# A change to a kernel

A Trainium2 kernel in raw Bass. Each change is traced through the code before it is run; then its result is given, and at the end why.

## The inputs

From the reference program:

~~~python
D_MODEL = 1024
BATCH = 1
SEQ = 512
DEPTH = 1
DEC_BATCH = 1
DEC_SEQ = 1024
PAST_LEN = 128
HEAD_DIM = 64
N_Q_A = 8
N_KV_A = 2
GROUP_A = N_Q_A // N_KV_A
N_HEADS_B = 8
WIDTH_A = N_Q_A * HEAD_DIM
WIDTH_B = N_HEADS_B * HEAD_DIM
MIX_WIDTH = WIDTH_A + WIDTH_B
KV_WIDTH_A = N_KV_A * HEAD_DIM
IN_PROJ_WIDTH = WIDTH_A + 2 * KV_WIDTH_A + 3 * WIDTH_B
Q_BLOCK = 128
GRID_W = 64
ROPE_AXIS_DIM = HEAD_DIM // 2
ROPE_THETA = 10000.0
NA_KH = 8
NA_KW = 16
D_FF = 2816
CONV_W = 3
PLE_DIM = 256
EPS = 1e-6
kernel_name = "hymba_gqa_natten_convffn_ple_encoder"
_drawn_inputs = setup_inputs
def setup_inputs(seed: int = 0) -> dict:
    key = jax.random.key(seed)
    ks = jax.random.split(key, 24)
    f32 = jnp.float32
    def nrm(k, shape, scale):
        return jax.random.normal(k, shape, f32) * scale
    def gain(k, shape):
        return 1.0 + 0.05 * jax.random.normal(k, shape, f32)
    return {
        "x_prompt": nrm(ks[0], (BATCH, SEQ, D_MODEL), 1.0),
        "x_sample": nrm(ks[1], (DEC_BATCH, DEC_SEQ, D_MODEL), 1.0),
        "p_prompt": nrm(ks[2], (DEPTH, BATCH, SEQ, PLE_DIM), 1.0),
        "p_sample": nrm(ks[3], (DEPTH, DEC_BATCH, DEC_SEQ, PLE_DIM), 1.0),
        "attn_norm": gain(ks[4], (DEPTH, D_MODEL)),
        "w_in": nrm(ks[5], (DEPTH, D_MODEL, IN_PROJ_WIDTH), D_MODEL ** -0.5),
        "q_norm_a": gain(ks[6], (DEPTH, HEAD_DIM)),
        "k_norm_a": gain(ks[7], (DEPTH, HEAD_DIM)),
        "rpb_b": nrm(ks[8], (DEPTH, N_HEADS_B, 2 * NA_KH - 1, 2 * NA_KW - 1), 0.1),
        "out_norm_a": gain(ks[9], (DEPTH, WIDTH_A)),
        "out_norm_b": gain(ks[10], (DEPTH, WIDTH_B)),
        "w_out": nrm(ks[11], (DEPTH, MIX_WIDTH, D_MODEL), MIX_WIDTH ** -0.5),
        "ffn_norm": gain(ks[12], (DEPTH, D_MODEL)),
        "w_up": nrm(ks[13], (DEPTH, D_MODEL, 2 * D_FF), D_MODEL ** -0.5),
        "conv_w": nrm(ks[14], (DEPTH, CONV_W, 2 * D_FF), CONV_W ** -0.5),
        "conv_b": nrm(ks[15], (DEPTH, 2 * D_FF), 0.02),
        "w_down": nrm(ks[16], (DEPTH, D_FF, D_MODEL), D_FF ** -0.5),
        "ple_norm": gain(ks[17], (DEPTH, D_MODEL)),
        "w_ple_gate": nrm(ks[18], (DEPTH, D_MODEL, D_MODEL), D_MODEL ** -0.5),
        "w_ple": nrm(ks[19], (DEPTH, PLE_DIM, D_MODEL), PLE_DIM ** -0.5),
        "final_norm": gain(ks[20], (D_MODEL,)),
    }
def setup_inputs(seed=0):
    import zlib
    import numpy as np
    out = dict(_drawn_inputs(seed))
    spreads = {}
    factors = {'conv_b': 4.965, 'ple_norm': 21.724}
    for name, (base, spread) in spreads.items():
        noise = np.random.default_rng([zlib.crc32(name.encode()), seed]).standard_normal(out[name].shape)
        drawn = base * np.exp(spread * noise) if base else spread * noise
        out[name] = __import__('jax').numpy.asarray(drawn.astype(out[name].dtype))
    for name, factor in factors.items():
        out[name] = (out[name] * factor).astype(out[name].dtype)
    return out
~~~

## The kernel

This version passes the check below. Parts that the changes do not touch are left out, as marked.

~~~python
from contextlib import ExitStack
import numpy as np
import concourse.bass as bass
from concourse import mybir
F32 = mybir.dt.float32
F32R = mybir.dt.float32r
ALU = mybir.AluOpType
ACT = mybir.ActivationFunctionType
AXX = mybir.AxisListType.X
P = 128
D = 1024
KT = D // P
TP, TS = 512, 1024
T = TP + TS
GT = 512
G = T // GT
# ... lines 17 to 19 left out
FF = 2816
NJ = FF // P
PLE = 256
# ... lines 23 to 62 left out
def build(nc, a):
    ctx = ExitStack()
    with ctx:
        def sem(name):
            return ctx.enter_context(nc.semaphore(name))
        base = ((nc.sbuf_base + 31) // 32) * 32
        KB = 1024
# ... lines 70 to 116 left out
        xst = c("xst", [KT, GT])
        sqx = c("sqx", [4, GT])
        oal, obl = over("oal", slots[0], [T]), over("obl", slots[1], [T])
        oq, oql, oqh = over("oq", late, [T], F32), over("oql", late, [T]), over("oqh", late, [T], F32R, 6 * KB)
        qsq, qsl = over("qsq", late, [2, GT], F32, 12 * KB), over("qsl", late, [2, GT], F32R, 12 * KB)
        mask_in, mask_r = over("mask_in", late, [T], F32, 16 * KB), over("mask_r", late, [T], F32R, 16 * KB)
# ... lines 123 to 126 left out
        qstd = c("qstd", [2, GT])
        qn = c("qn", [2, GT])
        qt = c("qt", [2, GT])
        obh = c("obh", [T], F32R)
        qs = c("qs", [G, GT])
        qsh = nc.alloc_sbuf_tensor_at("qsh", [P, 2, GT], F32R, offset=c.at)
        accx = c("accx", [2, GT])
# ... lines 134 to 138 left out
        QS, KH, KL = ({"A": [x, y], "B": [z, y]} for x, y, z in ((QA0, Q1, QB0), (KHA0, KH1, KHB0), (KLA0, KL1, KLB0)))
        value_home = c.at
        VA = [nc.alloc_sbuf_tensor_at(f"VA{s}", [P, T // P, DH], F32, offset=value_home + 3 * KB * s) for s in range(2)]
        c = Region(value_home + 12 * KB)
        probs_home = c.at
        PA = c("PA", [2, TS // P, 2 * P])
# ... lines 145 to 150 stand in the diff
        TR = c("TR", [TAB_ROWS, TAB_COLS])
        assert c.at <= H0 - 24 * KB, (c.at, H0)
        c = Region(X0)
        vraw = c("vraw", [T])
        acc_o = [c("acc_a", [T]), c("acc_b", [T])]
        sqo = c("sqo", [GT])
        osum = c("osum", [GT])
        TE = [c(f"TE{s}", [TAB_ROWS // VROWS, TAB_COLS * VROWS]) for s in range(2)]
        rspread = c("rspread", [2 * P])
        Q2 = [c("Q2_0", [T]), nc.alloc_sbuf_tensor_at("Q2_1", [P, T], F32, offset=value_home + 6 * KB)]
        assert c.at <= END, (c.at, END)
        c = Region(X0)
        rstd_h = c("rstd_h", [T])
        c = Region(X0 + 18 * KB)
        to = c("to", [2, 2, GT])
        sqh = c("sqh", [2, GT])
        assert c.at <= END
        c = Region(X0 + 6 * KB)
# ... lines 169 to 174 left out
        c = Region(X0 + 6 * KB)
        acc_h = c("acc_h", [T])
        acc_g = nc.alloc_sbuf_tensor_at("acc_g", [P, 2, GT], F32, offset=X0 + 6 * KB)
        sqe = [gate_t, nc.alloc_sbuf_tensor_at("sqe", [P, GT], F32, offset=X0 + 10 * KB)]
        PH0 = nc.alloc_sbuf_tensor_at("PH0", [P, T], F32R, offset=X0 + 12 * KB)
        PL0 = nc.alloc_sbuf_tensor_at("PL0", [P, T], F32R, offset=X0 + 18 * KB)
        PH1 = nc.alloc_sbuf_tensor_at("PH1", [P, T], F32R, offset=X0 + 24 * KB)
        PL1 = nc.alloc_sbuf_tensor_at("PL1", [P, T], F32R, offset=X0 + 30 * KB)
        PH, PL = [PH0, PH1], [PL0, PL1]
# ... lines 184 to 189 left out
        def cols(g, n=GT):
            return slice(g * n, (g + 1) * n)
        c_ld = sem("c_ld")
        w_ld = [sem("w_ld0"), sem("w_ld1")]
        w_sc = sem("w_sc")
        w_hi = sem("w_hi")
        w_lo = sem("w_lo")
        w_done = sem("w_done")
        stage_end = [sem("stage_end")]
        stored = sem("stored")
# ... lines 200 to 202 left out
        def load_weight(sp, n, slot, wait=True):
# ... lines 204 to 216 left out
        def split_hi(act, n, slot, scaled):
# ... lines 218 to 222 left out
            nc.scalar.activation(WH[:, slot, :], raw[:, slot, :], ACT.Copy).then_inc(w_hi, 1)
        def split_lo(dve, n, slot):
            dve.wait_ge(w_hi, n + 1)
            nc.vector.tensor_tensor(WL[:, slot, :], raw[:, slot, :], WH[:, slot, :].bitcast(F32),
                                    ALU.subtract).then_inc(w_lo, 1)
# ... lines 228 to 236 left out
        st_mm, st_std, st_r, st_bc, st_ok = (sem(f"st_{x}") for x in ("mm", "std", "r", "bc", "ok"))
# ... lines 238 to 261 left out
        def rms_row(act, number, bank, dst):
            act.wait_ge(st_bc, number)
            nc.scalar.activation(dst, ps[:, bank, :], ACT.Copy).then_inc(st_ok, 1)
        x_ld = [sem(f"x_ld{k}") for k in range(KT)]
        x_sq, x_acc, x_hi, x_lo = (sem(f"x_{x}") for x in ("sq", "acc", "hi", "lo"))
        p_rdy = sem("p_rdy")
        a_ev, b_ev = sem("a_ev"), sem("b_ev")
        q_sq, q_low, q_mean, q_std, q_rec, q_n, q_part, q_fin, blk_ok = (
            sem(f"q_{x}") for x in ("sq", "low", "mean", "std", "rec", "n", "part", "fin", "blk"))
        st_a, st_b, st_h = sem("st_a"), sem("st_b"), sem("st_h")
        a_hi, b_hi, h_hi, a_lo, b_lo, h_lo = (sem(x) for x in ("a_hi", "b_hi", "h_hi", "a_lo", "b_lo", "h_lo"))
        t_ldc = sem("t_ldc")
# ... lines 274 to 283 left out
        g_ld, begun, k_hi, k_lo, mk_ld, mk_hi, mk_st = (sem(x) for x in ("g_ld", "begun", "k_hi", "k_lo", "mk_ld", "mk_hi", "mk_st"))
# ... lines 285 to 287 left out
        def group_ready(eng, n, g):
            if g == 2:
                eng.wait_ge(w_done, n + 1)
# ... lines 291 to 294 left out
        def signal_group(mm, g):
            mm.then_inc(p_rdy if g < 2 else w_done, 1)
# ... lines 297 to 359 left out
        def s1_pool(pool):
            nc.gpsimd.memset(warm[:], 0.0).then_inc(begun, 1)
            pool.sem_inc(w_sc, 2)
# ... lines 363 to 377 left out
        def s1_tensor(pe):
# ... lines 379 to 398 left out
            def first_body():
# ... lines 400 to 418 left out
                mm.then_inc(w_done, 1)
# ... lines 420 to 424 left out
                mm.then_inc(w_done, 1)
# ... lines 426 to 448 left out
        def s1_scalar(act):
# ... lines 450 to 455 left out
            nc.scalar.activation(warm[:], warm[:], ACT.Copy).then_inc(begun, 1)
# ... lines 457 to 460 left out
            def x_split(g):
                for k in range(KT):
                    act.wait_ge(x_ld[k], 16 * (g + 1))
                    nc.scalar.activation(NH[:, k, cols(g)], xst[:, k, :], ACT.Copy).then_inc(x_hi, 1)
                    if g == 0:
                        if k == 0:
                            act.wait_ge(g_ld, 16)
                        for n in range(2):
                            if k == 0:
                                act.wait_ge(w_ld[n], 16)
                            part = cols(k, P)
# ... lines 472 to 500 left out
            def body(i):
# ... lines 502 to 519 left out
                if i == 3:
                    act.wait_ge(mk_ld, 16)
                    nc.scalar.activation(mask_r[:], mask_in[:], ACT.Copy).then_inc(mk_hi, 1)
# ... lines 523 to 536 left out
            nc.scalar.activation(blk_r[:], blk[:], ACT.Copy).then_inc(blk_ok, 1)
# ... lines 538 to 541 left out
        def s1_vector(dve):
            def x_low(g):
                for k in range(KT):
                    dve.wait_ge(x_hi, KT * g + k + 1)
                    nc.vector.tensor_tensor(NL[:, k, cols(g)], xst[:, k, :], NH[:, k, cols(g)].bitcast(F32),
                                            ALU.subtract).then_inc(x_lo, 1)
                    if g == 0:
                        for n in range(2):
                            first_part_ready(dve, k_hi, w_hi, n, k)
                            part = cols(k, P)
                            nc.vector.scalar_tensor_tensor(WL[:, n, part], raw[:, n, part], gains[:, 0, k:k + 1],
                                                           WH[:, n, part].bitcast(F32), ALU.mult,
                                                           ALU.subtract).then_inc(w_lo if k == KT - 1 else k_lo, 1)
# ... lines 555 to 558 left out
            def square_low(i, g):
                dve.wait_ge(q_sq, (i * 3 + g) * 2 + 2)
                nc.vector.tensor_tensor(qsl[:, g % 2, :], qsq[:, g % 2, :], qsh[:, g % 2, :].bitcast(F32), ALU.subtract).then_inc(q_low, 1)
# ... lines 562 to 581 left out
            def low_head(i, g):
                dve.wait_ge(h_hi, 3 * i + g + 1)
                nc.vector.scalar_tensor_tensor(oql[:, cols(g)], oq[:, cols(g)], -QSCALE if i < NA_TILES - 1 else 1.0,
                                               oqh[:, cols(g)].bitcast(F32), ALU.mult, ALU.subtract).then_inc(h_lo, 1)
            def low_plain(i, slot, g):
# ... lines 587 to 590 left out
                if PART[i, slot] == "q":
                    nc.vector.scalar_tensor_tensor(low, whole, -QSCALE, high.bitcast(F32), ALU.mult, ALU.subtract).then_inc(HALF_LO[slot], 1)
                else:
                    nc.vector.tensor_tensor(low, whole, high.bitcast(F32), ALU.subtract).then_inc(HALF_LO[slot], 1)
# ... lines 595 to 663 left out
        t_ld, tab = ([sem(f"{x}{s}") for s in range(2)] for x in ("t_ld", "tab"))
        q_ld, k_ld = ({kind: [sem(f"{x}{kind}{s}") for s in range(2)] for kind in "AB"} for x in ("q_ld", "k_ld"))
        v_ld = {kind: sem(f"v_ld{kind}") for kind in "AB"}
        all_stored = sem("all_stored")
        zeroed, pe_passed, dve_passed, sp_passed = (sem(x) for x in ("zeroed", "pe_passed", "dve_passed", "sp_passed"))
        s_rdy, m_done, e_done = sem("s_rdy"), sem("m_done"), sem("e_done")
# ... lines 670 to 675 stand in the diff
        QROW = {"A": lambda i: (i, 4, 5), "B": lambda i: (i * 3 + 6, i * 3 + 7, i * 3 + 8)}
        def probs(m, w):
            return PR[:, m % 2, 0:w]
        def score_bank(m, w):
# ... lines 680 to 686 left out
        def places(w):
            b0, b1 = split_blocks(w)
            return sorted((kb, kn, n) for n, (kb, kn) in enumerate(b0 + b1))
        def fills(kind, p, name):
            if kind == "A":
# ... lines 692 to 695 left out
        def keys_landed(kind, p):
            return 128 if kind == "A" else (p - NPAIR_A) * 48 + 64
        def queries_landed(kind, p):
            return p * 64 + 64 if kind == "A" else (p - NPAIR_A) * 48 + 64
        def load_piece(kind, name, row, s, dst, done):
            if kind == "B":
# ... lines 702 to 720 left out
        def load_masks(s):
            nc.sync.dma_start(Q2[s][DH:P, :], a["na_mask"][0:DH]).then_inc(q_ld["B"][s], 16)
            nc.sync.dma_start(KL["B"][s][DH:P, :], a["na_mask"][DH:P]).then_inc(k_ld["B"][s], 16)
# ... lines 724 to 745 left out
        oh_hi, oh_lo = sem("oh_hi"), sem("oh_lo")
        LAP = 4
        def new_values(kind, p, m, after, values_b, mine=range(VBLOCKS)):
# ... lines 749 to 753 left out
        def every_pair(eng, step):
# ... lines 755 to 757 left out
            steps("A", 0, 0, range(LAP), None, "A")
# ... lines 759 to 765 left out
            step("B", NPAIR, None, 0, "B", None)
            step("B", NPAIR, None, 1, "B", None)
        def s2_sync(sp):
            def load_table(i, s):
                if not isinstance(i, int) or i or s:
                    sp.wait_ge(tab[1 - s], i + s)
                    sp.sem_inc(sp_passed, 1)
                row = RPB_PADDED[1]
                for r in range(NA_ROWS):
                    src = bass.AP(tensor=a["rpb_tensor"], offset=(i * 2 + s) * (RPB_PADDED[0] * row) + row * r,
# ... lines 776 to 779 left out
            load_keys("A", 0, 1)
            load_queries("A", 0, 1)
# ... lines 782 to 785 left out
            sp.sem_inc(all_stored, 1)
            sp.wait_ge(t_rdy[1], fills("A", 0, ("V", 1)))
            load_values("B", 0)
            load_queries("B", 0, 0)
            load_keys("B", 0, 0)
# ... lines 791 to 796 stand in the diff
                    load_queries("A", i, s)
            scored(NPAIR_A - 1, 1)
            load_table(0, 1)
            load_queries("B", 0, 1)
            load_keys("B", 0, 1)
            load_masks(1)
            with sp.Fori(1, NPAIR_B) as i:
                sp.wait_ge(v_rdy, value_fills(i + (NPAIR_A - 1), VBLOCKS))
                sp.sem_inc(sp_passed, 1)
                load_values("B", i)
                for s in range(2):
                    scored(i + (NPAIR_A - 1), s)
                    sp.sem_inc(sp_passed, 1)
                    load_table(i, s)
                    load_queries("B", i, s)
                    load_keys("B", i, s)
        def s2_pool(pool):
            for s, count in ((o_done, O_FREE), (o_acc, ACC_FREE_O), (t_free[0], T_FREE), (t_free[1], T_FREE), (v_free, V_FREE)):
                pool.sem_inc(s, count)
            for n, (v, value) in enumerate(((neg1[:], -1.0), (acc_o[0][:], 0.0), (acc_o[1][:], 0.0))):
                at_least(pool, zeroed, n)
                nc.gpsimd.memset(v, value).then_inc(zeroed, 1)
# ... lines 819 to 824 stand in the diff
                    pool.wait_ge(m_done, i * ITEMS + ((NPAIR_A - 1) * ITEMS + 12 * (s + 1)))
                size = TAB_ROWS * TAB_COLS
                mirrored = bass.AP(tensor=TR, offset=size - 1, ap=[[size, P], [-VROWS * TAB_COLS, TAB_ROWS // VROWS], [-1, TAB_COLS], [-TAB_COLS, VROWS]])
                by_key = TE[s][:].rearrange("p a (b c) -> p a b c", c=VROWS)
# ... lines 829 to 851 left out
        def s2_tensor(pe):
            def values(kind, p, s):
                pe.wait_ge(v_ld["A"], 16)
                for b in range(2):
                    pe.wait_ge(t_free[b], fills(kind, p, ("V", s)) - 1 + T_FREE)
                    pe.sem_inc(pe_passed, 1)
# ... lines 858 to 861 left out
            def values_b(p, block):
                if block == 0:
                    pe.wait_ge(v_ld["B"], (p - NPAIR_A) * 16 + 16)
                pe.wait_ge(v_free, value_fills(p, block) + V_FREE)
                pe.sem_inc(pe_passed, 1)
# ... lines 867 to 870 left out
            def scores_b(p, m):
                s, g, t, _ = item(m)
                block, w = window("B", m)
                if m % 12 == 0:
                    pe.wait_ge(q_ld["B"][s], queries_landed("B", p))
                    pe.wait_ge(k_ld["B"][s], keys_landed("B", p))
# ... lines 877 to 881 left out
                nc.tensor.matmul(out, QS["B"][s][:, at:at + P].bitcast(F32R), keys(KH["B"][s]), start=True, stop=False)
                nc.tensor.matmul(out, Q2[s][:, at:at + P].bitcast(F32R), keys(KL["B"][s]), start=False, stop=True).then_inc(s_rdy, 1)
# ... lines 884 to 899 left out
            def turn(kind, p, m):
                _, w = window(kind, m)
                pe.wait_ge(e_done, p * ITEMS + m + 1)
                if kind == "B":
                    pe.wait_ge(t_free[m % 2], fills("B", p, ("T", m)) - 1 + T_FREE)
# ... lines 905 to 941 left out
            def weigh_both(p, b, m, before):
                s = b // 3
                for half in range(2):
                    pe.wait_ge(t_free[half], fills("B", p, ("T", m + half)) + T_FREE)
                if m < 12 and m % 4 == 0:
                    pe.wait_ge(v_free, value_fills(p, sum(KEY_BLOCKS[m // 4])) + V_FREE)
                if m % 4 == 0:
                    pe.wait_ge(o_done, p * 6 + b - 1 + (before == "A" and m == 0) + O_FREE)
# ... lines 950 to 965 left out
            def step(kind, p, i, m, before, after):
                if i is not None:
                    if m + 2 < ITEMS:
                        pe.wait_ge(e_done if kind == "A" else m_done, p * ITEMS + m + 1)
                        scores(kind, p, m + 2)
                    elif after:
                        pe.wait_ge(e_done if kind == "A" else m_done, p * ITEMS + m + 1)
# ... lines 973 to 987 left out
        def s2_scalar(act):
            def values(p, s):
                act.wait_ge(t_rdy[0], fills("A", p, ("V", s)))
                nc.scalar.activation(VA[s][:, 0:6, :], value_src(0), ACT.Copy).then_inc(t_free[0], 1)
            def values_b(p, block):
                act.wait_ge(v_rdy, value_fills(p, block) + 1)
                dst, src = value_part(block)
                nc.scalar.activation(dst, src, ACT.Copy).then_inc(v_free, 1)
# ... lines 996 to 1001 left out
            def turned(kind, p, m, b):
                _, w = window(kind, m)
                act.wait_ge(t_rdy[b], fills(kind, p, ("T", m)))
                if kind == "B":
                    nc.scalar.activation(turned_dst_b(m, w), turned_src(b, len(key_blocks(w))), ACT.Copy).then_inc(t_free[b], 1)
                else:
                    src = turned_src(b, len(split_blocks(w)[b]))
                    nc.scalar.activation(turned_dst(PA, m, w, b), src, ACT.Copy).then_inc(t_free[b], 1)
            def spread_copy(p, b):
                act.wait_ge(r_rdy, p * 6 + b + 1)
                nc.scalar.activation(rspread[:], ps[:, RBANK, 0:2 * P], ACT.Copy).then_inc(o_copy, 1)
            def out_copy(p, b):
                s, g = divmod(b, 3)
                act.wait_ge(pv_done, p * 6 + b + 1)
                act.wait_ge(o_done, p * 6 + b + O_FREE)
                nc.scalar.activation(osum[cols(s, DH), :], ps[DH:P, PVBANK, :], ACT.Copy).then_inc(o_copy, 1)
            def step(kind, p, i, m, before, after):
# ... lines 1019 to 1022 left out
                if kind == "A":
# ... lines 1024 to 1031 left out
                elif after:
                    exps(after, p + 1, m + 2 - ITEMS)
                if after is None and m in (6, 10):
                    n = OUT0 + m // 10
                    split_hi(act, n, n % 2, n + 1)
                if after is None and m in (15, 17):
                    ahead_hi(m == 17)
                new_values(kind, p, m, after, values_b, (0, 2, 4))
                if kind == "B" and m % 4 == 3:
                    spread_copy(p, m // 4)
                if over and own == "A":
# ... lines 1043 to 1048 stand in the diff
                    square(p, 0)
                if m == 23:
                    square(p, 1)
            def ahead_hi(n):
                act.wait_ge(s_rdy, (NPAIR - 1) * ITEMS + ITEMS // 2)
                k = FIRST_ORDER[n]
                nc.scalar.activation(NH[:, k, cols(0)], H[:, k, cols(0)], ACT.Copy).then_inc(oh_hi, 1)
# ... lines 1056 to 1060 left out
            exps("A", 0, 0)
            values(0, 0)
            exps("A", 0, 1)
            values(0, 1)
            every_pair(act, step)
        def s2_vector(dve):
            def values(p, s):
                dve.wait_ge(t_rdy[1], fills("A", p, ("V", s)))
# ... lines 1069 to 1072 left out
            def row_max(kind, p, m):
                s, g, t, _ = item(m)
                _, w = window(kind, m)
                if kind == "A":
                    dve.wait_ge(s_rdy, p * ITEMS + m + 1)
                    nc.vector.tensor_reduce(nmax[:, m:m + 1], score_bank(m, w), AXX, ALU.min).then_inc(m_done, 1)
                else:
# ... lines 1080 to 1083 left out
                    dve.sem_inc(dve_passed, 1)
# ... lines 1085 to 1118 left out
            def step(kind, p, i, m, before, after):
                own = kind if m > 1 else before
                over = read_out(kind, p, m, before, False)
                if i is not None:
                    if after is None and m == 18:
                        dve.wait_ge(oh_hi, 1)
                        k = FIRST_ORDER[0]
                        nc.vector.tensor_tensor(NL[:, k, cols(0)], H[:, k, cols(0)], NH[:, k, cols(0)].bitcast(F32),
                                                ALU.subtract).then_inc(oh_lo, 1)
                    if after is None and m in (8, 12):
# ... lines 1129 to 1132 left out
                    elif after:
                        row_max(after, p + 1, m + 2 - ITEMS)
                    if kind == "A" or m % 2 == 1:
                        turned(kind, p, m)
                if over and own == "B":
                    out("B", *over)
                if i is not None:
                    if m % 4 == 2:
# ... lines 1141 to 1146 stand in the diff
                            out("A", *ready)
                    new_values(kind, p, m, after, values_b, (1, 3, 5))
            row_max("A", 0, 0)
            values(0, 0)
            row_max("A", 0, 1)
            values(0, 1)
            every_pair(dve, step)
        r_free, r_t, r_s, h_up, h_sq, h_acc, acc_zero = (
            sem(x) for x in ("r_free", "r_t", "r_s", "h_up", "h_sq", "h_acc", "acc_zero"))
        o_rdy = sem("o_rdy")
        n_hi, n_lo, u_done, c_ok, tap, gl_ok, mul_ok, m_hi, m_lo, d_rdy, h_add = (
# ... lines 1158 to 1164 stand in the diff
        CALL5, ROW5 = CALL4 + G, ROW4 + G
        CALL6, ROW6 = CALL5 + G, ROW5 + G
        def group_sums(pe, call, acc, g, bank):
            if g:
# ... lines 1169 to 1185 left out
        def s3_pool(pool):
            pool.sem_inc(h_acc, 1)
            pool.wait_ge(pv_done, NPAIR * 6)
            nc.gpsimd.memset(rstd_h[:], 0.0).then_inc(acc_zero, 1)
# ... lines 1190 to 1208 left out
        def last_out_ready(eng, g):
            if g < 2:
                eng.wait_ge(o_rdy, 2 * LAST_M + g + 1)
            else:
                eng.wait_ge(w_done, OUT0 + N_OUT)
        def first_order(g):
            return range(KT) if g else FIRST_ORDER
        def s3_tensor(pe):
            def spread(n):
                rms_spread(pe, G + 1, ROWS_IN_TURN[n], G + n + 1, 7 - n % 2, G + n - 1 if n > 1 else None)
            def first_tile_out():
                pe.wait_ge(w_lo, OUT0 + 1)
                for g in range(G):
# ... lines 1222 to 1227 left out
                    mm.then_inc(o_rdy if g < 2 else w_done, 1)
# ... lines 1229 to 1235 left out
            def body(i, first=False):
                for second in range(2):
# ... lines 1238 to 1242 left out
                    for g in range(G):
# ... lines 1244 to 1247 left out
                        mm.then_inc(o_rdy if g < 2 else w_done, 1)
# ... lines 1249 to 1251 left out
        def s3_scalar(act):
            act.wait_ge(pv_done, NPAIR * 6)
            for g in range(G):
                act.wait_ge(o_done, NPAIR * 6 - (G - 1 - g) + O_FREE)
                for k in first_order(g)[0 if g else 2:]:
                    nc.scalar.activation(NH[:, k, cols(g)], H[:, k, cols(g)], ACT.Copy).then_inc(oh_hi, 1)
# ... lines 1258 to 1284 left out
            for g in range(G):
# ... lines 1286 to 1288 left out
                for k in range(KT):
# ... lines 1290 to 1293 left out
                    nc.scalar.activation(NH[:, k, cols(g)], H[:, k, cols(g)], ACT.Copy).then_inc(n_hi, 1)
        def s3_vector(dve):
            dve.wait_ge(pv_done, NPAIR * 6)
            for g in range(G):
                for n, k in enumerate(first_order(g)):
# ... lines 1299 to 1301 left out
                    nc.vector.tensor_tensor(NL[:, k, cols(g)], H[:, k, cols(g)], NH[:, k, cols(g)].bitcast(F32),
                                            ALU.subtract).then_inc(oh_lo, 1)
# ... lines 1304 to 1319 left out
            def body(i, seconds=(0, 1)):
                for second in seconds:
# ... lines 1322 to 1324 left out
                    for g in range(G):
                        if g < 2:
                            dve.wait_ge(o_rdy, i * 4 + (2 * second + g + 1))
                        else:
                            dve.wait_ge(w_done, n + 1)
# ... lines 1330 to 1338 left out
            for g in range(G):
                last_out_ready(dve, g)
                merge(i, 1, g)
                for k in range(KT):
# ... lines 1343 to 1345 left out
                    nc.vector.tensor_tensor(NL[:, k, cols(g)], H[:, k, cols(g)], NH[:, k, cols(g)].bitcast(F32),
                                            ALU.subtract).then_inc(n_lo, 1)
# ... lines 1348 to 1351 left out
        LAST_J = NJ - 1
        WD_A, WD_B = PLE0 - 2, PLE0 - 1
# ... lines 1354 to 1356 left out
        def first_tile(j):
            return j * 3 + (FF0 - 1)
        def in_pairs(eng, body):
            with eng.Fori(0, (NJ - 2) // 2) as q:
# ... lines 1361 to 1375 stand in the diff
            def body(j, odd):
                n = first_tile(j)
                scale_weight(pool, n, odd, 2, None)
                scale_weight(pool, n + 1, 1 - odd, 2, None)
# ... lines 1380 to 1393 left out
        def s4_tensor(pe):
            def norm_sums(g):
                pe.wait_ge(h_acc, LAST_C + g + 2)
                group_sums(pe, CALL4, rstd_h[:, cols(g)], g, 6)
            def norm_row(g):
                rms_spread(pe, CALL4 + g, g, ROW4 + g + 1, 7, ROW4 + g if g else None)
            for g in range(G):
                pe.wait_ge(n_lo, KT * (g + 1))
                for second in range(2):
# ... lines 1403 to 1407 left out
                    if g == G - 1:
                        mm.then_inc(w_done, 1)
# ... lines 1410 to 1417 left out
            def up(n, slot, bank, freed, added=None):
                pe.wait_ge(w_lo, n + 1)
                pe.wait_ge(u_done, freed)
# ... lines 1421 to 1424 left out
                mm.then_inc(w_done, 1)
            def down(n, slot, j):
                pe.wait_ge(w_lo, n + 1)
                pe.wait_ge(m_lo, j + 1)
                for c in range(NTILE):
# ... lines 1430 to 1434 left out
                    else:
                        pe.wait_ge(u_done, j * 2 + 3)
                    mm = three_pass(ps[:, bank, :], WH[:, slot, cols(m, P)], WL[:, slot, cols(m, P)], MH[:, cols(g)],
                                    ML[:, cols(g)], True, True)
                    mm.then_inc(d_rdy if c < NTILE - 1 else w_done, 1)
# ... lines 1440 to 1449 left out
            pe.wait_ge(w_lo, WD_A + 1)
            pe.wait_ge(m_lo, LAST_J)
            pe.wait_ge(h_add, (LAST_J - 1) * NTILE + H_FREE)
            for g in range(G):
                for m in (range(KT) if g < 2 else [*range(1, KT), 0]):
# ... lines 1455 to 1457 left out
                    elif bank < 6:
                        pe.wait_ge(u_done, 2 * LAST_J + (1 if bank < 3 else 2 if bank == 3 else 3))
# ... lines 1460 to 1463 left out
                if g == G - 1:
                    mm.then_inc(w_done, 1)
                if g == 0:
                    pe.wait_ge(w_lo, WD_B + 1)
                pe.wait_ge(e_lo, 1 if g == 0 else 2)
                for m in range(KT):
                    mm = three_pass(ps[:, END_BANKS[m], :], WH[:, 1, cols(m, P)], WL[:, 1, cols(m, P)],
                                    NH[:, LAST_M, cols(g)], NL[:, LAST_M, cols(g)], False, True)
                    mm.then_inc(w_done if (g, m) == (G - 1, KT - 1) else e_rdy, 1)
# ... lines 1473 to 1476 left out
        def end_ready(eng, g, m):
            if (g, m) == (G - 1, KT - 1):
                eng.wait_ge(w_done, WD_B + 1)
            else:
                eng.wait_ge(e_rdy, KT * g + m + 1)
        def s4_scalar(act):
# ... lines 1483 to 1486 left out
            def centre(j, gate):
                act.wait_ge(u_done, j * 2 + 1 + gate)
# ... lines 1489 to 1495 left out
            def gate_out(j):
# ... lines 1497 to 1500 left out
                act.wait_ge(w_done, first_tile(j + 1))
                nc.scalar.activation(MH[:], ca[:], ACT.Copy).then_inc(m_hi, 1)
# ... lines 1503 to 1515 left out
            f = LAST_J + NJ
            act.wait_ge(mul_ok, LAST_J + 1)
            for x, chunk in enumerate(CHUNKS):
                act.wait_ge(u_done, 2 * LAST_J + 2 + x)
# ... lines 1520 to 1524 left out
            def end_high(x):
                act.wait_ge(e_mul, x + 1)
                nc.scalar.activation(NH[:, LAST_M, CHUNKS[x]], ca[:, CHUNKS[x]], ACT.Copy).then_inc(e_hi, 1)
            end_gelu(0)
            end_high(0)
            end_gelu(1)
            for g in range(G):
# ... lines 1532 to 1549 stand in the diff
                        group_std(act, CALL5, 1, SUM_BANK5)
                    act.wait_ge(e_add, KT * g + m + 1)
                    nc.scalar.activation(NH[:, m, cols(g)], H[:, m, cols(g)], ACT.Copy).then_inc(f_hi, 1)
                    used = (KT - 1) * g + (max(m - 2, 1) if m > 1 else m - 1)
                    at_least(act, f_acc, used)
                    nc.scalar.activation(sqe[m % 2][:], H[:, m, cols(g)], ACT.Square).then_inc(f_sq, 1)
        def s4_vector(dve):
            for g in range(G):
                group_recip(dve, CALL4, g)
            def taps(j, gate, n):
                dve.wait_ge(w_done, n + 1)
                at_least(dve, tap, j * 8 + 4 * gate)
                nc.vector.tensor_tensor(u[:], flat(ps[:, 3 * gate:3 * gate + 3, :]), rstd_h[:], ALU.mult).then_inc(u_done, 1)
                dve.wait_ge(c_ok, j * 2 + 1 + gate)
                f = j + NJ * gate
                buf = cg if gate else ca
                t0 = j * 8 + 4 * gate
                for x, (w, to_, from_) in enumerate((
# ... lines 1568 to 1573 left out
            def gate_out(j, n):
# ... lines 1575 to 1578 left out
                nc.vector.tensor_tensor(ML[:], ca[:], MH[:].bitcast(F32), ALU.subtract).then_inc(m_lo, 1)
            def add_down(j, n, split_next):
                for c in range(NTILE):
# ... lines 1582 to 1584 left out
                    else:
                        dve.wait_ge(w_done, n + 1)
# ... lines 1587 to 1608 left out
            f = LAST_J + NJ
            dve.wait_ge(w_done, WD_A)
            dve.wait_ge(tap, LAST_J * 8 + 4)
            for x, chunk in enumerate(CHUNKS):
                nc.vector.tensor_tensor(u[:, chunk], flat(ps[:, 3:6, :])[:, chunk], rstd_h[:, chunk], ALU.mult).then_inc(u_done, 1)
# ... lines 1614 to 1625 left out
            def end_low(x):
                dve.wait_ge(e_hi, x + 1)
                nc.vector.tensor_tensor(NL[:, LAST_M, CHUNKS[x]], ca[:, CHUNKS[x]], NH[:, LAST_M, CHUNKS[x]].bitcast(F32),
                                        ALU.subtract).then_inc(e_lo, 1)
            end_tap(0, 0)
            end_tap(0, 2)
            end_tap(1, 0)
            end_mul(0)
# ... lines 1634 to 1642 stand in the diff
                                        ALU.subtract).then_inc(f_lo, 1)
            def added(g, m):
                end_ready(dve, g, m)
                h = H[:, m, cols(g)]
                nc.vector.tensor_tensor(h, h, ps[:, END_BANKS[m], :], ALU.add).then_inc(e_add, 1)
            for m in range(KT):
                added(0, m)
                if m == 1:
# ... lines 1651 to 1657 stand in the diff
                if m % 2:
                    rest(0, 1 + m // 2)
            group_recip(dve, CALL5, 0)
            for m in range(KT):
# ... lines 1662 to 1669 stand in the diff
            for m in range(KT):
                rest(1, m)
                if m == 3:
                    group_recip(dve, CALL5, 1)
        NQ = KT // 2
        SCALED4 = FF0 + 2 * NJ
# ... lines 1676 to 1678 left out
        def gate_ready(eng, q, x):
            s, g = UNITS[q][x]
            if g == G - 1:
                eng.wait_ge(w_done, PLE0 + 3 * q + 2 + s)
# ... lines 1683 to 1698 left out
        def s5_pool(pool):
# ... lines 1700 to 1704 left out
            for g in range(1, G):
                pool.wait_ge(st_ok, ROW6 + g + 1)
                pool.wait_ge(y_act, KT * (g + 1) - sum(Y_DVE[:g + 1]))
                for m in range(Y_DVE[g], KT):
                    h = H[:, m, cols(g)]
                    nc.gpsimd.tensor_tensor(h, h, rstd_h[:, cols(g)], ALU.mult).then_inc(y_pool, 1)
        def s5_tensor(pe):
            def ple(q, c, ks):
                s, g = divmod(c, G)
                slot = (PLE0 + 3 * q) % 2
                for k in ks:
                    w = cols(2 * s + k, P)
                    mm = three_pass(ps[:, c, :], WH[:, slot, w], WL[:, slot, w], PH[k][:, cols(g)], PL[k][:, cols(g)], k == 0, k == 1)
                if k:
                    mm.then_inc(pl_rdy if c < 5 else w_done, 1)
            def gate(q, x, bank):
                s, g = UNITS[q][x]
                n = PLE0 + 3 * q + 1 + s
                pe.wait_ge(w_lo, n + 1)
                for k in range(KT):
                    if q == 0 and s == 0:
                        pe.wait_ge(f_lo, KT * g + k + 1)
# ... lines 1727 to 1739 stand in the diff
            rms_spread(pe, CALL5, 0, ROW5 + 1, 5)
            gate(0, 0, 7)
            pe.wait_ge(f_acc, (KT - 1) * 3)
            group_sums(pe, CALL5, acc_g[:, 0, :], 2, SUM_BANK5)
# ... lines 1744 to 1747 left out
            for q in range(NQ):
                if q:
                    pe.wait_ge(w_lo, PLE0 + 3 * q + 1)
                    for c in range(6):
                        pe.wait_ge(g_mul, 6 * (q - 1) + UNITS[q - 1].index(divmod(c, G)) + 1)
# ... lines 1753 to 1764 left out
                        rms_spread(pe, CALL6 + g, g, ROW6 + g + 1, ROW_BANKS[g])
            pe.wait_ge(g_acc, 6 * NQ)
            group_sums(pe, CALL6, acc_h[:, cols(2)], 2, SUM_BANK)
# ... lines 1768 to 1774 stand in the diff
                s, g = UNITS[q][x]
                act.wait_ge(g_t, u_ + 1)
                nc.scalar.activation(gate_t[:], gate_t[:], ACT.Sigmoid).then_inc(g_sig, 1)
                if u_ == 6 * NQ - 2:
                    group_std(act, CALL6, 1, SUM_BANK)
                if u_ == 6 * NQ - 1:
                    rms_row(act, ROW6 + 2, ROW_BANKS[1], rstd_h[:, cols(1)])
# ... lines 1782 to 1816 left out
        def s5_vector(dve):
# ... lines 1818 to 1821 left out
            def unit(q, x, early=None, late=None):
# ... lines 1823 to 1831 left out
                nc.vector.tensor_tensor(gate_t[:], bank, rstd_h[:, cols(g)], ALU.mult).then_inc(g_t, 1)
# ... lines 1833 to 1839 left out
                if x == 0 or q == 0 and c == 5 or q == NQ - 1:
                    if c == 5 or q:
                        dve.wait_ge(w_done, PLE0 + 3 * q + 1)
# ... lines 1843 to 1855 left out
            def rest(m):
                dve.wait_ge(f_hi, KT * (G - 1) + m + 1)
                nc.vector.tensor_tensor(NL[:, m, cols(G - 1)], H[:, m, cols(G - 1)], NH[:, m, cols(G - 1)].bitcast(F32),
                                        ALU.subtract).then_inc(f_lo, 1)
# ... lines 1860 to 1961 left out
def layout(x):
# ... lines 1963 to 1982 left out
    for j in range(1, NJ):
        tiles += [up(j, 0), up(j, 1), w_down[P * (j - 1):P * j]]
    tiles.append(w_down[P * (NJ - 1):])
# ... lines 1986 to 1988 left out
    conv = x["conv_w"][0].reshape(3, 2 * NJ, P).transpose(2, 1, 0).reshape(P, -1)
# ... lines 1990 to 1994 left out
    arrays = {"w": np.stack(tiles), "xT": cat_t(x["x_prompt"], x["x_sample"]), "pT": cat_t(x["p_prompt"][0], x["p_sample"][0]),
# ... lines 1996 to 2000 left out
def program(nc, arrays):
    a = {}
    for name, v in arrays.items():
        h = nc.dram_tensor(f"in_{name}", v.shape, mybir.dt.from_np(v.dtype), kind="ExternalInput")
        a[name] = h.ap()
        if name == "rpb":
            a["rpb_tensor"] = h
# ... lines 2008 to 2013 stand in the diff
    build(nc, a)
def kernel(**inputs):
    import concourse.bacc as bacc
# ... lines 2017 to 2023 left out
~~~

## The check

Each version is built for the chip and then run in the instruction-level simulator with its race detector on. The run must end, and the outputs must be finite and agree with the reference within bounds. A version can fail by a data race, a semaphore race, a deadlock, NaN or inf, wrong values, a read of memory that it has not written, or a refusal by the build. The simulator fills memory that was never written with NaN and refuses most reads of bytes that still belong to an earlier tile.

## Change 1, to the kernel above

~~~diff
--- before.py
+++ after.py
@@ -145,6 +145,9 @@
         PF = nc.alloc_sbuf_tensor_at("PF", [P, 2, 3, 2 * P], F32, offset=probs_home)
         lows_home = c.at
         VF = c("VF", [VBLOCKS, len(NA_LEFT), P])
+        PE_IN = [nc.alloc_sbuf_tensor_at(f"PE_IN{x}", [P, GT], F32, offset=lows_home + 6 * KB * x) for x in range(2)]
+        PE_HI = [nc.alloc_sbuf_tensor_at(f"PE_HI{x}", [P, GT], F32R, offset=lows_home + 6 * KB * x + 2 * KB) for x in range(2)]
+        PE_LO = [nc.alloc_sbuf_tensor_at(f"PE_LO{x}", [P, GT], F32R, offset=lows_home + 6 * KB * x + 4 * KB) for x in range(2)]
         c = Region(lows_home + 16 * KB)
         PR = c("PR", [2, TS])
         SC = c("SC", [2, 3 * P])
@@ -670,6 +673,9 @@
         t_rdy, t_free = ([sem(f"{x}{b}") for b in range(2)] for x in ("t_rdy", "t_free"))
         ri_ok, r_rdy, pv_done, o_copy, o_sum, o_done, o_sq, o_acc, v_rdy, v_free = (
             sem(x) for x in ("ri_ok", "r_rdy", "pv_done", "o_copy", "o_sum", "o_done", "o_sq", "o_acc", "v_rdy", "v_free"))
+        pe_hi, pe_lo, pe_st = (sem(x) for x in ("pe_hi", "pe_lo", "pe_st"))
+        pe_ld = [sem(f"pe_ld{x}") for x in range(2)]
+        PIECES = PLE // P * G
         O_FREE = T_FREE = ACC_FREE_O = V_FREE = 1
         TBANK, PVBANK, RBANK, VBANK = 4, 6, 7, 3
         PVBANK_B = (6, 2)
@@ -791,6 +797,20 @@
             sp.wait_ge(mk_st, 16)
             load_masks(0)
             load_table(0, 0)
+            for n in range(PIECES):
+                k, g = divmod(n, G)
+                if n < 2:
+                    nc.sync.dma_start(PE_IN[n][:], a["pT"][cols(k, P), cols(g)]).then_inc(pe_ld[n % 2], 16)
+            for n in range(PIECES):
+                k, g = divmod(n, G)
+                sp.wait_ge(pe_lo, n + 1)
+                nc.sync.dma_start(a["p_split"][0, k, :, cols(g)], PE_HI[n % 2][:].bitcast(F32)).then_inc(pe_st, 16)
+                nc.sync.dma_start(a["p_split"][1, k, :, cols(g)], PE_LO[n % 2][:].bitcast(F32)).then_inc(pe_st, 16)
+                if n + 2 < PIECES:
+                    sp.wait_ge(pe_st, 32 * (n + 1))
+                    k, g = divmod(n + 2, G)
+                    nc.sync.dma_start(PE_IN[n % 2][:], a["pT"][cols(k, P), cols(g)]).then_inc(pe_ld[n % 2], 16)
+            sp.wait_ge(pe_st, 32 * PIECES)
             with sp.Fori(1, NPAIR_A) as i:
                 for s in range(2):
                     scored(i - 1, s)
@@ -819,6 +839,12 @@
             pool.wait_ge(zeroed, 3)
             scale_weight(pool, OUT0, 0, 1, OUT0 + 1)
             scale_weight(pool, OUT0 + 1, 1, 1, OUT0 + 2)
+            for n in range(PIECES):
+                pool.wait_ge(pe_ld[n % 2], 16 * (n // 2 + 1))
+                nc.gpsimd.tensor_copy(PE_HI[n % 2][:], PE_IN[n % 2][:]).then_inc(pe_hi, 1)
+                pool.wait_ge(pe_hi, n + 1)
+                nc.gpsimd.tensor_tensor(PE_LO[n % 2][:], PE_IN[n % 2][:], PE_HI[n % 2][:].bitcast(F32),
+                                        ALU.subtract).then_inc(pe_lo, 1)
             def table(i, s):
                 pool.wait_ge(t_ld[s], (i + 1) * (16 * NA_ROWS))
                 if not isinstance(i, int) or i:
@@ -1043,6 +1069,8 @@
                     out_copy(*over)
                 if m == 3 and before is None:
                     act.wait_ge(all_stored, 1)
+                if m == 10 and kind == "A" and after == "B":
+                    act.wait_ge(pe_st, 32 * PIECES)
                 if m == 3 and before:
                     square(p - 1, 2)
                 if m == 19:
@@ -1141,6 +1169,8 @@
                         inverse(p, m // 4)
                     if m == 3 and before is None:
                         dve.wait_ge(all_stored, 1)
+                    if m == 10 and kind == "A" and after == "B":
+                        dve.wait_ge(pe_st, 32 * PIECES)
                     if m % 4 == 2:
                         ready = read_out(kind, p, m - 1, before, False)
                         if ready and (kind if m > 2 else before) == "A":
@@ -1158,7 +1188,7 @@
             sem(x) for x in ("n_hi", "n_lo", "u_done", "c_ok", "tap", "gl_ok", "mul_ok", "m_hi", "m_lo", "d_rdy", "h_add"))
         e_cen, e_tap, e_gl, e_mul, e_hi, e_lo, e_rdy, e_add, f_sq, f_acc, f_hi, f_lo = (
             sem(x) for x in ("e_cen", "e_tap", "e_gl", "e_mul", "e_hi", "e_lo", "e_rdy", "e_add", "f_sq", "f_acc", "f_hi", "f_lo"))
-        p_ld, p_hi, p_lo = sem("p_ld"), sem("p_hi"), sem("p_lo")
+        p_ld = [sem("p_ld0"), sem("p_ld1")]
         acc_zero3, pl_rdy, gt_rdy, g_t, g_sig, g_mul, g_up, g_sq, g_acc, y_dve, y_pool, y_act, warmed = (
             sem(x) for x in ("acc_zero3", "pl_rdy", "gt_rdy", "g_t", "g_sig", "g_mul", "g_up", "g_sq", "g_acc", "y_dve", "y_pool", "y_act", "warmed"))
         CALL4, ROW4 = G + 2, G + 6
@@ -1361,15 +1391,18 @@
                 body(q * 2 + 1, 0)
                 body(q * 2 + 2, 1)
         def s4_sync(sp):
+            def load_split(k):
+                for part, t in enumerate((PH[k], PL[k])):
+                    nc.sync.dma_start(t[:].bitcast(F32), a["p_split"][part, k]).then_inc(p_ld[k], 16)
             with sp.Fori(0, (N_FF - 2) // 2) as i:
                 load_weight(sp, i * 2 + (FF0 + 2), 0)
                 load_weight(sp, i * 2 + (FF0 + 3), 1)
             load_weight(sp, PLE0, 0)
             load_weight(sp, PLE0 + 1, 1)
-            sp.wait_ge(u_done, 2 * NJ + 1)
-            nc.sync.dma_start(rstd_h[:], a["pT"][0:P, :]).then_inc(p_ld, 16)
-            sp.wait_ge(p_lo, 1)
-            nc.sync.dma_start(rstd_h[:], a["pT"][P:2 * P, :]).then_inc(p_ld, 16)
+            sp.wait_ge(e_lo, 2)
+            load_split(0)
+            sp.wait_ge(w_done, WD_A + 1)
+            load_split(1)
         def s4_pool(pool):
             pool.sem_inc(h_add, H_FREE)
             pool.sem_inc(mul_ok, 1)
@@ -1532,18 +1565,10 @@
                 for m in range(KT):
                     if (g, m) == (0, 2):
                         end_high(1)
-                    if (g, m) == (0, 5):
-                        act.wait_ge(p_ld, 16)
-                        act.wait_ge(e_lo, 2)
-                        nc.scalar.activation(PH[0][:], rstd_h[:], ACT.Copy).then_inc(p_hi, 1)
                     if (g, m) == (1, 3):
                         group_std(act, CALL5, 0, END_BANKS[0])
                     if (g, m) == (1, 6):
                         split_hi(act, PLE0, 0, None)
-                    if (g, m) == (1, 7):
-                        act.wait_ge(p_ld, 32)
-                        act.wait_ge(w_done, WD_A + 1)
-                        nc.scalar.activation(PH[1][:], rstd_h[:], ACT.Copy).then_inc(p_hi, 1)
                     if (g, m) == (2, 2):
                         split_hi(act, PLE0 + 1, 1, FF0 + 2 * NJ + 1)
                     if (g, m) == (2, 5):
@@ -1634,9 +1659,6 @@
             split_lo(dve, WD_B, 1)
             end_low(0)
             end_tap(1, 2)
-            def p_low(k):
-                dve.wait_ge(p_hi, k + 1)
-                nc.vector.tensor_tensor(PL[k][:], rstd_h[:], PH[k][:].bitcast(F32), ALU.subtract).then_inc(p_lo, 1)
             def rest(g, m):
                 dve.wait_ge(f_hi, KT * g + m + 1)
                 nc.vector.tensor_tensor(NL[:, m, cols(g)], H[:, m, cols(g)], NH[:, m, cols(g)].bitcast(F32),
@@ -1651,7 +1673,6 @@
                     end_mul(1)
                 if m == 4:
                     end_low(1)
-            p_low(0)
             rest(0, 0)
             for m in range(KT):
                 added(1, m)
@@ -1662,8 +1683,6 @@
                 added(2, m)
                 if m == 2:
                     split_lo(dve, PLE0, 0)
-                if m == 5:
-                    p_low(1)
             split_lo(dve, PLE0 + 1, 1)
             for m in range(5, KT):
                 rest(0, m)
@@ -1727,13 +1746,14 @@
                     mm = project(ps[:, bank, :], n % 2, g, [k], k == 0, k == KT - 1)
                 mm.then_inc(gt_rdy if g < G - 1 else w_done, 1)
             pe.wait_ge(w_lo, PLE0 + 1)
+            pe.wait_ge(p_ld[0], 32)
             for c in range(5):
                 pe.wait_ge(e_add, KT * (G - 1) + c + 3)
                 ple(0, c, (0,))
             pe.wait_ge(e_add, KT * (G - 1) + 1)
             pe.wait_ge(f_acc, (KT - 1) * 2)
             group_sums(pe, CALL5, acc_g[:, 1, :], 1, SUM_BANK5)
-            pe.wait_ge(p_lo, 2)
+            pe.wait_ge(p_ld[1], 32)
             for c in range(5):
                 ple(0, c, (1,))
             pe.wait_ge(e_add, KT * G)
@@ -1768,7 +1788,6 @@
             rms_spread(pe, CALL6 + 2, 2, ROW6 + 3, ROW_BANKS[2])
         def s5_scalar(act):
             def row5(g):
-                act.wait_ge(p_lo, 2)
                 rms_row(act, ROW5 + g + 1, 5, rstd_h[:, cols(g)])
             def unit(q, x):
                 u_ = 6 * q + x
@@ -2008,6 +2027,7 @@
     a["qkv"] = nc.dram_tensor("qkv", (N_IN, P, T), F32, kind="Internal").ap()
     for name in ("qkh", "qkl"):
         a[name] = nc.dram_tensor(name, (N_IN, P, T), F32, kind="Internal").ap()
+    a["p_split"] = nc.dram_tensor("p_split", (2, PLE // P, P, T), F32, kind="Internal").ap()
     a["in_na_mask"] = a["na_mask"]
     a["na_mask"] = nc.dram_tensor("na_mask_r", (P, T), F32, kind="Internal").ap()
     a["yT"] = nc.dram_tensor("out_yT", (D, T), F32, kind="ExternalOutput").ap()
~~~

### Trace

1. Hunks, in order.
- Layout: `PE_IN`, `PE_HI` and `PE_LO`, two slots each, at `lows_home`.
- Semaphores: `pe_hi`, `pe_lo`, `pe_st`, `pe_ld[2]`, plus `PIECES`.
- `s2_sync`: loads and stores of split pieces, before the A loop.
- `s2_pool`: copy and subtract per piece.
- ACT and DVE steps: wait `pe_st` at m 10 of the last A pair.
- `p_ld` becomes two semaphores; `p_hi` and `p_lo` go.
- `s4_sync`: `load_split(0)` and `load_split(1)` replace the `pT` loads into `rstd_h`.
- `s4_scalar`, `s4_vector`: PH copies and `p_low` removed.
- `s5_tensor`: waits on `p_ld[0]`, `p_ld[1]`. `row5` loses its `p_lo` wait.
- `program`: DRAM `p_split`.

2. Layout. GT is 512 fp32, 2 KiB. Slot 0 holds IN at 0..2 KiB, HI at 2..4, LO at 4..6; slot 1 takes 6..12. `c = Region(lows_home + 16 * KB)` starts PR, so nothing reaches PR. PA ends at `lows_home`. `Q2_1` is at `value_home + 6 * KB`, 6 KiB long, ending at `probs_home`. The only printed stage 2 tenant of these 12 KiB is VF, the B values. No growth of the total. The change nets four semaphores; the printed names stay well below the 256 that the Trainium skill's overview gives.

3. Stage 1 bytes under these slots. Can `PE_IN[0]` land while stage 1 still uses them? SP has by then passed the lines that lead to `sp.sem_inc(all_stored, 1)`, then `t_rdy[1]` for the first A values, then `mk_st` 16. The waits before `all_stored` are in omitted lines; its name and its use as the gate for ACT and DVE fit a finished stage 1. Pool writes HI and LO only after `pe_ld`, so it inherits SP's order.

4. Piece loop: `PIECES` is 256 // 128 * 3 = 6.
n=0: load adds 16 to `pe_ld[0]`; Pool waits 16, copies, waits `pe_hi` 1, subtracts, `pe_lo` 1. SP waits 1, stores HI and LO, waits `pe_st` 32, loads n=2 into slot 0.
n=2: k,g = 0,2; Pool waits `pe_ld[0]` 32.
n=3: k,g = 1,0; `pe_ld[1]` 32.
n=5: Pool waits `pe_ld[1]` 48; SP waits `pe_lo` 6, issues the last stores, no reload, then waits 192.
Could Pool overwrite HI[0] at n=2 while its store reads it? The n=2 load is issued after `pe_st` 32, at which point exactly two stores have been issued, so 32 is a full total. The same holds at 64, 96 and 128. `pe_ld` has one load in flight per semaphore. The Trainium skill's DMA page warns that two DMAs sharing a count can satisfy a partial wait early; every wait here asks for all that was issued, which closes it.

5. Pool operands. All are SBUF, as the GPSIMD page requires. Copy then subtract on one engine is covered by `pool.wait_ge(pe_hi, n + 1)`. Does an F32-to-F32R copy on Pool round as the ACT copy did? The skill does not say. If it rounded differently, the subtraction would still measure the residue against what was stored; if it did not round at all, LO would be zero and accuracy would drop. No printed line shows that failure, so this stays a small risk.

6. Deadlock in stage 2. SP waits on Pool, and Pool's preceding work is three memsets and two `scale_weight` calls. The weight loads are in omitted lines; no printed line of `s2_sync` after the pieces loads OUT0, and Pool needed both before table work already. `load_table(0, 0)` precedes the pieces, so Pool's first table job has its input. ACT and DVE wait at m=10 of the last A pair; SP reached 192 before its A loop even started. No cycle.

7. VF against the piece buffers. In `s2_scalar` the new wait sits after `new_values(...)` within step m=10. Does any VF write come at m ≤ 10? The lines of `new_values` are left out. Values for B go through `VBANK` 3. A scores are up to 1024 wide, two banks for each parity within banks 0 to 3, and are still produced for item m+2 up to item 23. B values therefore fit only late in that pair. Both VF writers, ACT and DVE, hold their own wait. Besides, A loads for later pairs sit behind SP's 192 wait: `load_queries("A", i, s)` are issued after it, so PE's later A scores already imply the pieces are finished. The last A pair cannot run before then if NPAIR_A exceeds 1, which the loop from 1 to NPAIR_A suggests. This closes VF even without the exact m.

8. DRAM `p_split`. Each [part, k] block of [P, T] is written by three column pieces of 512, all 12 stores landed at 192. SP itself waited 192 and later reads in `load_split`. Every byte is written before it is read.

9. PH0 and PL0. Formerly ACT wrote PH0 after `e_lo` 2; DVE wrote PL0 after `p_hi` 1 and after `added(0, 7)`. Now both come from SP after `e_lo` 2. Can PL0 arrive too early? `e_lo` 2 is `end_low(1)`, after `added(0, 4)`, so PE has finished WD_A for group 0. Between there and the old place, DVE does `added` 5 to 7 and `rest`, touching H, NH and NL. ACT's `end_high(1)`, the gelus and DVE's taps and `end_mul(1)` all lead into `e_lo` 2. WD_A for groups 1 and 2 was not awaited by the old PL0 write either. `acc_g` and `sqe` occupy 6..12 KiB, below PH0 at 12.

10. PH1 and PL1. SP waits `w_done` WD_A + 1, the same wait ACT had, with `e_lo` 2 already passed. MH and ML readers on PE are finished by it. The two loads for k share `p_ld[k]`, and PE waits the full 32.

11. PE consumers. `p_ld[0]` 32 precedes k=0, `p_ld[1]` 32 precedes k=1. The removed `p_lo` 2 also proved DVE progress; bank reuse is still covered by `e_add` 16+c+3, up to 23, then 24 later. PE waiting for SP: SP needs `e_lo` 2 and WD_A done, both earlier than this PE point. No cycle.

12. `rstd_h`. `row5` overwrites it without `p_lo`. The last old reader is DVE's chunk multiply into `u`, which raises `u_done`; ACT waited `2 * LAST_J + 2 + x`, x up to 1, which is 2 * NJ + 1. That closes it. The pT staging in `rstd_h` is gone, so no other reader remains there.

13. Weighing. The riskiest new access is the early DMA into PL0, closed by `sp.wait_ge(e_lo, 2)`; next is VF reuse, closed by the 192 waits. What remains is hidden lines and Pool's F32R copy. The forecast is that the version should pass.

Verdict before the run: it passes the check (chance of passing: 80 in 100).

### Result

The version passed the check.

## Why change 1 passed

A near version failed with a semaphore race:

~~~text
SemaphoreRace: Pool (I-856) waits for semaphore $191 pe_ld >= 16, which can be met by SP (I-356) (incremented it to 16) and also by SP (I-357) (incremented it to 32): on hardware the wait may pass after either.
~~~

From that version to this one (the hunks that bear on the fault; 6 others are left out):

~~~diff
--- before.py
+++ after.py
@@ -674,5 +674,6 @@
         ri_ok, r_rdy, pv_done, o_copy, o_sum, o_done, o_sq, o_acc, v_rdy, v_free = (
             sem(x) for x in ("ri_ok", "r_rdy", "pv_done", "o_copy", "o_sum", "o_done", "o_sq", "o_acc", "v_rdy", "v_free"))
-        pe_ld, pe_hi, pe_lo, pe_st, p_split_ok = (sem(x) for x in ("pe_ld", "pe_hi", "pe_lo", "pe_st", "p_split_ok"))
+        pe_hi, pe_lo, pe_st = (sem(x) for x in ("pe_hi", "pe_lo", "pe_st"))
+        pe_ld = [sem(f"pe_ld{x}") for x in range(2)]
         PIECES = PLE // P * G
         O_FREE = T_FREE = ACC_FREE_O = V_FREE = 1
@@ -800,5 +801,5 @@
                 k, g = divmod(n, G)
                 if n < 2:
-                    nc.sync.dma_start(PE_IN[n][:], a["pT"][cols(k, P), cols(g)]).then_inc(pe_ld, 16)
+                    nc.sync.dma_start(PE_IN[n][:], a["pT"][cols(k, P), cols(g)]).then_inc(pe_ld[n % 2], 16)
             for n in range(PIECES):
                 k, g = divmod(n, G)
@@ -809,7 +810,6 @@
                     sp.wait_ge(pe_st, 32 * (n + 1))
                     k, g = divmod(n + 2, G)
-                    nc.sync.dma_start(PE_IN[n % 2][:], a["pT"][cols(k, P), cols(g)]).then_inc(pe_ld, 16)
+                    nc.sync.dma_start(PE_IN[n % 2][:], a["pT"][cols(k, P), cols(g)]).then_inc(pe_ld[n % 2], 16)
             sp.wait_ge(pe_st, 32 * PIECES)
-            sp.sem_inc(p_split_ok, 1)
             with sp.Fori(1, NPAIR_A) as i:
                 for s in range(2):
@@ -841,5 +841,5 @@
             scale_weight(pool, OUT0 + 1, 1, 1, OUT0 + 2)
             for n in range(PIECES):
-                pool.wait_ge(pe_ld, 16 * (n + 1))
+                pool.wait_ge(pe_ld[n % 2], 16 * (n // 2 + 1))
                 nc.gpsimd.tensor_copy(PE_HI[n % 2][:], PE_IN[n % 2][:]).then_inc(pe_hi, 1)
                 pool.wait_ge(pe_hi, n + 1)
~~~

The place most easily broken is the start of the piece loop. SP issues the loads of `PE_IN[0]` and `PE_IN[1]` back to back with no wait between them, while Pool needs to know that slot 0 in particular has landed.

The near version counted both on one `pe_ld`. Its message names the fault: Pool (I-856) waits for `pe_ld >= 16`, which SP (I-356) or SP (I-357) can meet. The Trainium skill's DMA page gives the rule: DMAs complete on up to 16 engines that finish independently, so two in flight on one semaphore can fill the count before the first has fully landed. It asks for one semaphore per in-flight slot.

In this version `.then_inc(pe_ld[n % 2], 16)` and `pool.wait_ge(pe_ld[n % 2], 16 * (n // 2 + 1))` do that. Each semaphore has one load outstanding. The next load of slot 0 is issued only after `sp.wait_ge(pe_st, 32 * (n + 1))`. The stores it counts follow `pe_lo`, which follows Pool's wait, so no later increment can meet the wait for 16. The last values are 48 on each semaphore.

Two stores do share `pe_st`, but each wait asks for everything issued so far: 32, 64, 96, 128, then 192. No partial total is used.

The trace in hindsight. The forecast was right. Step 4 decided it: one load in flight per `pe_ld`, and full totals on `pe_st`, with the skill's warning applied.

Step 9 is false in "DVE does `added` 5 to 7 and `rest`": `rest(0, 0)` stood after `p_low(0)`, so only `added` 5 to 7 lay between.

Step 7 rested on left-out lines for `new_values` and score banks, and took NPAIR_A above 1 from the loop. Steps 3, 9 and 10 also leaned on left-out lines for earlier uses of the bytes. The pass settles in simulation the doubts over Pool's F32R copy, VF reuse and the early write of PL0; a run on the chip is not run.

To carry over. When a change prefetches into two slots by DMA, check that each slot has its own load semaphore and that a slot's next load is ordered after the wait on its previous one, or after that previous load's increment. Loads in flight together may share a count only if every wait that counts one of them counts them all.
